# A change to a kernel

A Trainium2 kernel in raw Bass for eight cores. Each change is traced through the code before it is run; then its result is given, and at the end why.

## The inputs

From the reference program:

~~~python
D_MODEL = 1024
BATCH = 1
SEQ = 128
DEPTH = 2
DEC_BATCH = 1
DEC_SEQ = 512
PAST_LEN = 256
GRID_W = 64
HEAD_DIM = 64
RET_HEADS = 4
RWKV_HEADS = 8
MLSTM_HEADS = 4
RET_W = RET_HEADS * HEAD_DIM
RWKV_W = RWKV_HEADS * HEAD_DIM
MLSTM_W = MLSTM_HEADS * HEAD_DIM
MIX_W = RET_W + RWKV_W + MLSTM_W
RWKV_DECAY_RANK = 64
RWKV_A_RANK = 64
RWKV_GATE_RANK = 128
MLSTM_GATES = 2 * 2 * MLSTM_HEADS
RET_IN = 4 * RET_W
RWKV_IN = 3 * RWKV_W + RWKV_DECAY_RANK + RWKV_A_RANK + RWKV_GATE_RANK
MLSTM_IN = 4 * MLSTM_W + MLSTM_GATES
IN_COLS = RET_IN + RWKV_IN + MLSTM_IN
CHUNK = 128
ROPE_BASE = 10000.0
PEER_HEADS = 8
PEER_NKEYS = 128
PEER_EXPERTS = PEER_NKEYS * PEER_NKEYS
PEER_QDIM = 256
PEER_HALF = PEER_QDIM // 2
PEER_TOPK = 16
PEER_BLOCK = 128
DEEPNORM_ALPHA = (2 * DEPTH) ** 0.25
DEEPNORM_BETA = (8 * DEPTH) ** -0.25
LN_EPS = 1e-5
kernel_name = 'hybrid_ret_rwkv7_mlstm_peer_dit_step'
~~~

The reference program's inputs, by name, type and shape, before any split over the cores:

~~~text
x_prompt: float32 [1, 128, 1024]
x_sample: float32 [1, 512, 1024]
c: float32 [1, 1024]
state_ret: float32 [1, 2, 2, 4, 64, 64]
state_rwkv: float32 [1, 2, 2, 8, 64, 64]
state_mlstm_c: float32 [1, 2, 2, 4, 64, 64]
state_mlstm_n: float32 [1, 2, 2, 4, 64]
state_mlstm_m: float32 [1, 2, 2, 4]
c_ctx: float32 [1024]
w_mod: float32 [2, 1024, 6144]
b_mod: float32 [2, 6144]
w_in: float32 [2, 1024, 3856]
w_out: float32 [2, 1024, 1024]
ret_decay: float32 [2, 2, 4]
ret_gn: float32 [2, 2, 256]
rwkv_mu: float32 [2, 1792]
rwkv_w0: float32 [2, 2, 512]
rwkv_w_up: float32 [2, 2, 64, 512]
rwkv_a0: float32 [2, 2, 512]
rwkv_a_up: float32 [2, 2, 64, 512]
rwkv_g_up: float32 [2, 128, 512]
rwkv_kk: float32 [2, 512]
rwkv_ka: float32 [2, 512]
rwkv_rk: float32 [2, 512]
rwkv_gn: float32 [2, 2, 512]
mlstm_conv: float32 [2, 3, 512]
mlstm_gate_bias: float32 [2, 2, 2, 4]
mlstm_gn: float32 [2, 2, 256]
ln1: float32 [2, 2, 1024]
ln2: float32 [2, 2, 1024]
peer_wq: float32 [2, 1024, 2048]
peer_keys: float32 [2, 8, 2, 128, 128]
peer_u: float32 [2, 16384, 1024]
peer_v: float32 [2, 16384, 1024]
~~~

## The kernel

This version passes the check below. Parts that the changes do not touch are left out, as marked.

~~~python
from contextlib import ExitStack
import concourse.bass as bass
from concourse import mybir
P = 128
D_MODEL = 1024
KC = D_MODEL // P
NT = 4
TOK = NT * P
CORES = 8
LAT_CORES = 6
PRE_CORES = CORES - LAT_CORES
OWN_TILES = NT // 2
# ... lines 13 to 16 left out
OWN = 88
DEPTH = 2
HD = 64
CT_RW = 14
CT = CT_RW + 4
COLS = 1 + TOK + 1
IN = TOK
EXPERTS = P * P
TM = 1552
ML_V, ML_O, GATES = 1024, 1280, 1536
TOKEN_PARTS = ((ML_O, 272, 16), (0, 256, 0), (256, 256, 256), (512, 256, 256), (768, 256, 0), (ML_V, 256, 256))
GATE_PART = 0
OWN_CHANNELS = (0, 1, 2, 3, 13, 14, 15)
OWN_COLS = OWN_TILES * P + 16
# ... lines 31 to 58 left out
    def __init__(self, eng, sem, before=0):
        self.eng, self.sem, self.before, self.n = eng, sem, before, 0
    def inc(self, ins):
        self.n += 1
        ins.then_inc(self.sem, 1)
    def sync(self):
        self.eng.wait_ge(self.sem, self.before + self.n)
# ... lines 66 to 68 left out
class Phase:
    def __init__(self, nc, sems):
        self.nc, self.names, self.ctx = nc, sems.split(), ExitStack()
    def __enter__(self):
        self.s = {n: self.ctx.enter_context(self.nc.semaphore(f"{n}_{self.nc.next_id()}")) for n in self.names}
        return self
    def __exit__(self, *a):
        self.ctx.close()
    def sem(self, n):
        return self.s[n]
    def sb(self, name, shape, dt=F32):
        return tile(self.nc, self.ctx, name, shape, dt)
    def meet(self):
        nums = [h.num for h in self.s.values()]
        self.nc.gpsimd.sem_clear(range(min(nums), max(nums) + 1))
        self.nc.all_engine_barrier()
def bc(ap, axis, n):
    v = ap.unsqueeze(axis)
    shape = list(v.shape)
    shape[axis] = n
    return v.to_broadcast(shape)
def tile_cols(t):
    return t * P + 1
def load_all(nc, loads):
    with Phase(nc, "loaded") as ph:
        with nc.Block() as block:
            @block.sync
            def _(sp):
                for to, given in loads:
                    sp.dma_start(to, given).then_inc(ph.sem("loaded"), 16)
                sp.wait_ge(ph.sem("loaded"), 16 * len(loads))
        ph.meet()
def build(nc, D):
    with ExitStack() as ctx:
        def sb(name, shape, dt=F32):
            return tile(nc, ctx, name, shape, dt)
        PS = ctx.enter_context(nc.psum_tensor("PS", [P, 8, 512], F32))
        ident = sb("ident", [P, P])
        ones = sb("ones", [P, P])
        modT = sb("modT", [P, 32])
        scond = sb("scond", [P, KC, 1])
        gcol = sb("gcol", [P, 2, KC])
        keep = sb("keep", [P, NT, 2])
        edge = sb("edge", [P, 1])
# ... lines 113 to 115 left out
        row_loaded = [ctx.enter_context(nc.semaphore(f"row{b}_loaded")) for b in range(BUFS_DENSE + BUFS_OWN)]
# ... lines 117 to 119 left out
        for layer in range(DEPTH):
            last = layer == DEPTH - 1
            src = X if layer else D["x"]
            with ExitStack() as mixer:
                def mb(name, shape, dt=F32):
                    return tile(nc, mixer, name, shape, dt)
                B = {"chan": mb("chan", [P, CT, COLS]),
# ... lines 127 to 169 left out
MOD_W = 2 * D_MODEL
def load_mod(sp, S, D, layer, wm, parts):
    for n in range(KC * len(parts)):
        part, kc = parts[n // KC], n % KC
        if n >= 3:
            sp.wait_ge(S("w_used"), n - 2)
        sp.dma_start(wm[:, n % 3, :], D["w_mod"][layer][kc * P:(kc + 1) * P, part * MOD_W:(part + 1) * MOD_W]).then_inc(S(f"w{n % 3}_loaded"), 16)
def mod_rows(pe, S, PS, scond, ones, bmod, wm, n, bank):
    pe.wait_ge(S(f"w{n % 3}_loaded"), 16 * (n // 3 + 1))
    for c in range(4):
        mm = pe.matmul(PS[0:1, bank + c, :], scond[:, n % KC, :], wm[:, n % 3, c * 512:(c + 1) * 512], start=(n % KC == 0), stop=False)
# ... lines 181 to 189 left out
def load_columns(sp, S, D, layer, M):
    sp.dma_start(M["bmod"][:], D["b_mod"][layer][0:1, 0:MOD_W]).then_inc(S("bias_loaded"), 16)
    load_mod(sp, S, D, layer, M["wm"], (0,))
def make_columns(pe, S, PS, scond, ident, ones, M):
# ... lines 194 to 198 left out
        mm = pe.transpose(PS[:, 4, j:j + 1], M["mrow"][:, j * P:(j + 1) * P], ident[0:1, 0:1])
    mm.then_inc(S("cols_ready"), 1)
def turn_rows(dve, S, PS, modT, M):
    dve.wait_ge(S("rows_ready"), 1)
    dve.tensor_copy(M["mrow"][:], PS[0:1, 0:4, :].rearrange("p b n -> p (b n)")).then_inc(S("rows_kept"), 1)
    keep_columns(dve, S, PS[:, 4, 0:16], modT, 0)
def keep_columns(dve, S, cols, modT, first):
    dve.wait_ge(S("cols_ready"), 1)
    dve.tensor_copy(modT[:, first:first + 16], cols).then_inc(S("mod_ready"), 1)
    dve.wait_ge(S("mod_ready"), 1)
    scale = modT[:, first + 8:first + 16]
    dve.tensor_scalar(scale, scale, 1.0, None, ALU.add).then_inc(S("mod_ready"), 1)
    dve.wait_ge(S("mod_ready"), 2)
def normalise(nc, X, hT, modT, first, PS, ident, nt, hi=None, lo=None, columns=None):
    with Phase(nc, "x_loaded stats_ready var_ready root_ready inv_ready norm_ready turned cols_act cols_dve hi_ready lo_ready " + ("cond_loaded silu_ready " + MOD_COLUMNS if columns else "")) as ph:
        S = ph.sem
        x = ph.sb("nx", [P, nt, D_MODEL])
        xn = ph.sb("nxn", [P, 2, D_MODEL])
        if columns:
            D, scond, ones = columns
# ... lines 219 to 222 left out
        def cols(t):
            return slice(t * P, (t + 1) * P)
        def turned(t, k):
# ... lines 226 to 229 left out
        with nc.Block() as block:
# ... lines 231 to 238 left out
            def _(dve):
# ... lines 240 to 248 left out
                dve.wait_ge(S("root_ready"), 1)
                dve.reciprocal(rs[:, 1, :], rs[:, 0, :]).then_inc(S("inv_ready"), 1)
                dve.wait_ge(S("inv_ready"), 1)
                def norm(t):
                    if t >= 2:
                        dve.wait_ge(S("turned"), t - 1)
                    dve.tensor_scalar(xn[:, t % 2, :], x[:, t, :], mv[:, t, 0:1], rs[:, 1, t:t + 1], ALU.subtract, ALU.mult).then_inc(S("norm_ready"), 1)
                def low_half(t):
                    dve.wait_ge(S("hi_ready"), t + 1)
                    c = cols(t)
                    dve.tensor_tensor(lo[:, :, c], hT[:, :, c], hi[:, :, c].bitcast(F32), ALU.subtract).then_inc(S("lo_ready"), 1)
                for t in range(min(2, nt)):
                    norm(t)
                if columns:
                    turn_rows(dve, S, PS, modT, M)
                for t in range(nt):
                    dve.wait_ge(S("turned"), t + 1)
                    for k in range(HALF_K, KC):
                        dve.tensor_scalar(hT[:, k, cols(t)], turned(t, k), modT[:, first + 8 + k:first + 9 + k], modT[:, first + k:first + k + 1],
                                          ALU.mult, ALU.add).then_inc(S("cols_dve"), 1)
                    if t + 2 < nt:
                        norm(t + 2)
                    if hi is not None and t:
                        low_half(t - 1)
                if hi is None:
# ... lines 274 to 278 left out
            def _(act):
                if columns:
                    act.wait_ge(S("cond_loaded"), 16)
                    act.activation(scond[:], cond[:], ACT.Silu).then_inc(S("silu_ready"), 1)
                    load_rows(act)
                act.wait_ge(S("var_ready"), 1)
                act.activation(rs[:, 0, :], rs[:, 0, :], ACT.Sqrt).then_inc(S("root_ready"), 1)
                for t in range(nt):
                    act.wait_ge(S("turned"), t + 1)
                    for k in range(HALF_K):
                        act.activation(hT[:, k, cols(t)], turned(t, k), ACT.Identity,
                                       scale=modT[:, first + 8 + k:first + 9 + k], bias=modT[:, first + k:first + k + 1]).then_inc(S("cols_act"), 1)
                    if hi is not None:
                        act.wait_ge(S("cols_act"), HALF_K * (t + 1))
                        act.wait_ge(S("cols_dve"), (KC - HALF_K) * (t + 1))
                        act.activation(hi[:, :, cols(t)], hT[:, :, cols(t)], ACT.Copy).then_inc(S("hi_ready"), 1)
                act.wait_ge(S("cols_act"), HALF_K * nt)
            @block.tensor
            def _(pe):
                if columns:
                    pe.wait_ge(S("silu_ready"), 1)
                    make_columns(pe, S, PS, scond, ident, ones, M)
                    pe.wait_ge(S("mod_ready"), 2)
                for t in range(nt):
                    pe.wait_ge(S("norm_ready"), t + 1)
                    for k in range(KC):
                        mm = pe.transpose(turned(t, k), xn[:, t % 2, k * P:(k + 1) * P], ident[:])
                    mm.then_inc(S("turned"), 1)
        ph.meet()
def project_in(nc, D, layer, hh, hl, B, edge, modT, gcol, scond, PS, ident, ones):
    chan, tokm, prm, kkn, gates = B["chan"], B["tokm"], B["prm"], B["kkn"], B["gates"]
    own = layer == DEPTH - 1
    NP, NM = CT + len(TOKEN_PARTS), 2 * KC
    chan_cols = [OWN_COLS if own and i in OWN_CHANNELS else TOK for i in range(CT)]
    width = [P] * CT + [w for _, w, _ in TOKEN_PARTS]
    parts = []
    for i, (at, w, for_all) in enumerate(TOKEN_PARTS):
        for t in range(NT):
            skip = w - for_all if own and t >= OWN_TILES else 0
            if skip < w:
                parts.append((i, t, at, skip, w))
# ... lines 320 to 347 stand in the diff
                sp.dma_start(prm[:], D["prm"][layer]).then_inc(S("prm_loaded"), 16)
                for i in range(NP):
                    if i >= 2:
                        sp.wait_ge(S("split"), i - 1)
                    if i < CT:
                        given = D["w_ch"][layer, i]
                    else:
                        at, w, _ = TOKEN_PARTS[i - CT]
                        given = D["w_tm"][layer][:, :, at:at + w]
                    sp.dma_start(piece(raw, i), given).then_inc(S(f"p{i % 2}_loaded"), 16)
# ... lines 358 to 372 stand in the diff
                    pool.memset(part, 0.0).then_inc(S("zeroed"), 1)
# ... lines 374 to 380 stand in the diff
                    pe.wait_ge(S("squared"), j + 1)
                    if j == 0:
                        pe.wait_ge(S("c_loaded"), 16 * len(loads))
                    for t in range(NT):
# ... lines 385 to 401 stand in the diff
                            mm = pe.matmul(PS[:, i % 2, 0:cols], piece(w, i)[:, k, :], x[:, k, 0:cols], start=(n == 0), stop=(n == 3 * KC - 1))
                            n += 1
# ... lines 404 to 425 stand in the diff
                    if i >= NP:
                        return
                    act.wait_ge(S(f"p{i % 2}_loaded"), 16 * (i // 2 + 1))
                    if i >= 2:
                        if i - 2 < CT:
                            act.wait_ge(S("acc_ready"), i - 1)
                        else:
# ... lines 433 to 475 stand in the diff
                        act.wait_ge(S("gate_in"), 1)
                        for d in range(2):
                            act.activation(lz[:, :, d, :], logf[d], ACT.Abs).then_inc(S("gate_abs"), 1)
                        act.wait_ge(S("gate_abs"), 2)
# ... lines 480 to 573 stand in the diff
SIDES = "solve tok tail z cross av cum".split()
def scan_units(layer):
    if layer < DEPTH - 1:
        return [((0, j, half), (1, NT - 1 - j, half)) for j in range(NT) for half in range(2)]
    lone = [((1, t, 0), (1, t, 1)) for t in range(NT - 1, OWN_TILES - 1, -1)]
    return lone + [((0, j, half), (1, OWN_TILES - 1 - j, half)) for j in range(OWN_TILES) for half in range(2)]
def side_rounds(units):
    order = [(0, n) for n in ("z", "av", "cum")]
    for u in range(len(units)):
        for n in SIDES:
            v = u - 1 if n in ("solve", "tail") else u + 1 if n in ("z", "av", "cum") else u
            if 0 <= v < len(units):
                order.append((v, n))
    order += [(len(units) - 1, n) for n in ("solve", "tail")]
    return {r: i for i, r in enumerate(order)}
def rwkv(nc, D, layer, B, keep, PS, ident, ones):
    with ExitStack() as ctx:
        W = {n: tile(nc, ctx, "r_" + n, s) for n, s in {
            "tri": [P, 2, 2 * P], "masks": [P, 2, 4, P], "lvl": [P, 4, P],
            "lora": [P, 2, 512], "w0": [1, 2, 512], "state": [P, 2, 4, HD]}.items()}
        for n, s in {"s0": [P, 2, P], "bt": [P, 2, P], "kt": [P, 2, P], "KR": [P, 2, 2, P], "GE": [P, 4, 3, P], "L": [P, 4, P], "T": [P, 4, HD],
                     "E": [P, 4, P], "ET": [P, 4, P], "Z": [P, 4, P], "ZT": [P, 4, P], "sg": [P, 2, P], "a": [P, 2, P], "rhn": [P, 4 * HD],
                     "sa": [P, 4 * HD], "eM": [P, 2], "vt": [P, 2, HALF_C], "bk": [P, 2, 2 * HALF_C], "G1": [P, 2, 4, P], "ePC": [P, 2, 2]}.items():
            W[n] = [tile(nc, ctx, f"r_{n}{d}", s) for d in range(2)]
        loads = [(W["tri"][:], D["c_tri"]), (W["masks"][:], D["c_masks"]), (W["lvl"][:], D["c_lvl"]),
                 (W["lora"][:], D["lora"][layer]), (W["state"][:], D["s_rwkv"][layer]), (W["w0"][:], D["w0"][layer])]
        with Phase(nc, "loaded zeroed") as ph:
            with nc.Block() as block:
                @block.sync
                def _(sp):
                    for to, given in loads:
                        sp.dma_start(to, given).then_inc(ph.sem("loaded"), 16)
                    sp.wait_ge(ph.sem("loaded"), 16 * len(loads))
                @block.gpsimd
                def _(pool):
                    zeroed = [W["s0"][0], W["s0"][1], B["Y"], B["la_hist"], B["m_hist"]]
                    for part in zeroed:
                        pool.memset(part[:], 0.0).then_inc(ph.sem("zeroed"), 1)
                    pool.wait_ge(ph.sem("zeroed"), len(zeroed))
            ph.meet()
        rwkv_scan(nc, B, W, PS, ident, ones, keep, scan_units(layer), OWN_TILES if layer == DEPTH - 1 else NT)
def rwkv_scan(nc, B, W, PS, ident, ones, keep, units, out_tiles):
    chan, prm, kkn, Y, hist, state = B["chan"], B["prm"], B["kkn"], B["Y"], B["rwkv_hist"], W["state"]
# ... lines 617 to 621 left out
    with Phase(nc, "dve_step hist_kept " + " ".join(f"{n}{d}" for n in names.split() for d in range(2))) as ph:
        def S(name, d):
            return ph.sem(f"{name}{d}")
        def main(d, b, n=P):
            return PS[:, 4 * d + b, 0:4 * n].rearrange("p (h n) -> p h n", n=n)
        def side(d, at, n):
            return PS[:, 4 * d + 3, at:at + n]
# ... lines 629 to 632 left out
        def where(u, d):
            way, t, half = units[u][d]
            return way, t, half, slice(tile_cols(t), tile_cols(t) + P), t < out_tiles
# ... lines 636 to 640 left out
        with nc.Block() as block:
            @block.tensor
            def _(pe):
                def z_round(u, d):
                    way, t, half, cols, _ = where(u, d)
                    free_side(pe, u, "z", d)
                    c = slice(half * HALF_C, (half + 1) * HALF_C)
                    pe.matmul(side(d, 0, HALF_C), chan[0:64, 12, cols], lora[0:64, way, c], start=True, stop=False)
                    pe.matmul(side(d, 0, HALF_C), ones[0:1, :], W["w0"][0:1, way, c], start=False, stop=True).then_inc(S("side_made", d), 1)
                def av_round(u, d):
                    way, t, half, cols, _ = where(u, d)
                    free_side(pe, u, "av", d)
                    for c in range(2):
                        C = 2 * half + c
                        pe.matmul(side(d, c * P, P), lora[64:128, way, C * P:(C + 1) * P], chan[64:128, 12, cols], start=True, stop=True)
                    for c in range(2):
                        mm = pe.transpose(side(d, HALF_C + c * P, P), chan[:, 8 + 2 * half + c, cols], ident[:])
# ... lines 658 to 670 left out
                def cross_round(u, d):
# ... lines 672 to 674 left out
                    for at, kr, g in ((0, 1, 2), (HALF_C, 0, 1))[:2 if where(u, d)[4] else 1]:
                        for h, j, q, s in HEADS:
                            pe.matmul(side(d, at + h * HD, HD), KR[:, j, kr, :], s0[:, j, (h % 2) * HD:(h % 2 + 1) * HD], start=True, stop=False)
                            mm = pe.matmul(side(d, at + h * HD, HD), GE[:, s, g, :], vt[:, u % 2, h * HD:(h + 1) * HD], start=False, stop=True)
# ... lines 679 to 798 left out
            def _(act):
# ... lines 800 to 802 left out
                def keep_av(u, d):
                    way, t, half, cols, _ = where(u, d)
                    side_is_made(act, u, "av", d)
                    for c in range(2):
                        at = 14 + 4 * way + 2 * half + c
                        act.activation(W["a"][d][:, c, :], side(d, c * P, P), ACT.Sigmoid, bias=prm[:, at:at + 1]).then_inc(S("rate_ready", d), 1)
                    act.activation(W["vt"][d][:, u % 2, :], side(d, HALF_C, HALF_C), ACT.Copy).then_inc(S("side_kept", d), 1)
                def exponents(u, d):
# ... lines 811 to 814 left out
                    act.activation(W["eM"][d][:], both[:, :, 1, first], ACT.Exp, scale=-1.0).then_inc(S("exp_ready", d), 1)
                    act.activation(W["sg"][d][:], both[:, :, 0, :], ACT.Exp, scale=-1.0).then_inc(S("exp_ready", d), 1)
                    act.activation(KR[:, :, 0, :], both[:, :, 0, :], ACT.Exp).then_inc(S("exp_ready", d), 1)
                    act.activation(KR[:, :, 1, :], both[:, :, 1, :], ACT.Exp).then_inc(S("side_kept", d), 1)
                def keep_tok(u, d):
                    side_is_made(act, u, "tok", d)
                    act.activation(W["bk"][d][:, u % 2, :], side(d, 0, 512), ACT.Copy).then_inc(S("side_kept", d), 1)
                def keep_solution(u, d):
                    side_is_made(act, u, "solve", d)
                    act.activation(W["sa"][d][:], side(d, 0, HALF_C), ACT.Copy).then_inc(S("side_kept", d), 1)
# ... lines 825 to 867 left out
            def _(pool):
                def snapshot(u, d):
                    way, _, half, _, _ = where(u, d)
# ... lines 871 to 887 left out
            def _(dve):
                ch = Chain(dve, ph.sem("dve_step"))
                def keys(u, d):
                    way, t, half, cols, _ = where(u, d)
# ... lines 892 to 898 left out
                def features(u, d):
                    way, t, half, cols, _ = where(u, d)
# ... lines 901 to 909 left out
                def start_state(u, d):
                    way, t, half, _, _ = where(u, d)
                    at = NT - 1 - t if way else t
# ... lines 913 to 927 left out
                def begin_inverse(u, d):
                    way = units[u][d][0]
                    rows = PS[:, 4 * d + 1:4 * d + 3, 0:HALF_C].rearrange("p x (j n) -> p x j n", n=P)
                    def turned(i):
# ... lines 932 to 937 left out
                def finish_unit(u, d):
                    way, t, half, _, out = where(u, d)
# ... lines 940 to 954 left out
                def take_cross(u, d):
                    way, t, half, _, out = where(u, d)
# ... lines 957 to 1022 left out
def linear(nc, D, layer, B, keep, PS, ident, ones):
    with ExitStack() as ctx:
        def sb(name, shape, dt=F32):
            return tile(nc, ctx, name, shape, dt)
# ... lines 1027 to 1038 left out
        loads = [(W["cum"][:], D["c_cum"]), (W["negm"][:], D["c_negm"]), (W["dist"][:], D["c_dist"]),
# ... lines 1040 to 1083 left out
def linear_tiles(nc, B, W, PS, ident, ones, keep, step, dirs, tiles):
    chan, tokm, gates, Y = B["chan"], B["tokm"], B["gates"], B["Y"]
# ... lines 1086 to 1095 left out
    with Phase(nc, "cur_ready v_ready qk_turned qk_ready b_ready diag_ready cb_ready logs_ready w_ready s_ready sc_ready "
                   "sct_turned sct_ready out_ready state_ready hist_ready state_read start_read dve_step") as ph:
        S = ph.sem
        with nc.Block() as block:
# ... lines 1100 to 1105 left out
            def _(act):
                for d in dirs:
                    t, c0 = tiles[d], tile_cols(tiles[d])
                    qk, gc, qT, kT = work("qk gc qT kT", d)
# ... lines 1110 to 1133 left out
            def _(dve):
                ch = Chain(dve, S("dve_step"))
                for d in dirs:
                    b, c, gc, diag = work("b c gc diag", d)
                    kept = keep[:, ds(step, 1), d]
# ... lines 1139 to 1144 left out
                for d in dirs:
                    b, c, gl, g, mn, Dm, sm = work("b c gl g mn Dm sm", d)
                    cb = heads(d, 1, P)
# ... lines 1148 to 1160 left out
                for d in dirs:
                    f, sm, ku, qk, cs, SC, Dm = work("f sm ku qk cs SC Dm", d)
# ... lines 1163 to 1176 left out
                for d in dirs:
                    f, num, cs = work("f num cs", d)
# ... lines 1179 to 1201 left out
            def _(pe):
                for d in dirs:
                    gc, qk, kT = work("gc qk kT", d)
# ... lines 1205 to 1243 left out
def mix_out(nc, D, layer, B, src, dst, gcol, PS, ident, ones, sel=None, own_idx=None, own_loaded=None):
    chan, tokm, prm, Y = B["chan"], B["tokm"], B["prm"], B["Y"]
# ... lines 1246 to 1250 left out
    with Phase(nc, SEMS) as ph:
        S = ph.sem
# ... lines 1253 to 1257 left out
        loads = [(W["gup"][:], D["g_up"][layer]), (W["gn"][:], row_bc(D["gn"], layer)), (W["ln"][:], row_bc(D["ln1"], layer)),
                 (W["hsel"][:], D["c_hsel"])]
        x, sq = W["x"], W["sq"]
        with nc.Block() as block:
# ... lines 1262 to 1305 left out
            def _(act):
# ... lines 1307 to 1320 left out
                def second(t):
# ... lines 1322 to 1438 left out
    dve.tensor_scalar(y, y, mv[:, 0:1], mv[:, 3:4], ALU.subtract, ALU.mult).then_inc(S("norm_ready"), 1)
def route(nc, D, layer, hh, hl, PS, ident, nt, picks, slots=None):
    with ExitStack() as ctx:
        iota = tile(nc, ctx, "iota", [P, P])
        with ExitStack() as c2:
# ... lines 1444 to 1448 left out
            with Phase(nc, "e_ready exp_ready slots_ready slots_kept turned dve_step u0_loaded u1_loaded uhi_ready u_split h_ready gelu_ready "
                           "ahead0_stored ahead1_stored ahead2_stored ahead3_stored") as ph:
                K = {n: ph.sb("k_" + n, s, dt) for n, s, dt in (
# ... lines 1452 to 1465 left out
        S = ph.sem
# ... lines 1467 to 1516 left out
        S = ph.sem
# ... lines 1518 to 1533 left out
                pe.sem_inc(S("acc_ready"), 2)
# ... lines 1535 to 1563 left out
                pool.sem_inc(S("split"), 2)
# ... lines 1565 to 1567 left out
                        pool.tensor_tensor(wl[:, b], wt[:, b], wh[:, b].bitcast(F32), ALU.subtract).then_inc(S("split"), 1)
# ... lines 1569 to 1598 left out
    S = ph.sem
# ... lines 1600 to 1683 left out
                ch.inc(dve.tensor_copy(K["at"][:], K["ti"][:]))
# ... lines 1685 to 1714 left out
                ch(dve.tensor_reduce(K["sum"][:], tv[:], AX, ALU.add))
                ch(dve.reciprocal(K["sum"][:], K["sum"][:]))
                dve.tensor_tensor(sl[:, 2, :].rearrange("p (h k) -> p h k", h=8), tv[:], bc(K["sum"][:], 2, TOPK), ALU.mult).then_inc(S("slots_ready"), 1)
# ... lines 1718 to 1751 left out
def spread(nc, D, slots, iota, PS):
    OCT, SETS, BANKS = 8, 4, 7
    ROUNDS = TD // OCT
    QB = NB // 4
    with Phase(nc, "iota_placed first_ready second_ready gated w_ready w_read s0_stored s1_stored") as ph:
        S = ph.sem
# ... lines 1758 to 1812 left out
        S = ph.sem
# ... lines 1814 to 1978 left out
        S = ph.sem
# ... lines 1980 to 2026 left out
        acc = (W["out"], W["sum"][:])[s % 2]
# ... lines 2028 to 2037 left out
        S = ph.sem
        number, index = ph.sb("x_number", [P, P]), ph.sb("x_index", [P, P], U32)
        second, gate = ph.sb("x_second", [P, P]), ph.sb("x_gate", [P, P])
# ... lines 2041 to 2046 left out
        sums = PS[0:OWN, 4:6, :]
# ... lines 2048 to 2119 left out
        S = ph.sem
# ... lines 2121 to 2180 left out
    inc = [(s <= t).astype(float), (s >= t).astype(float)]
# ... lines 2182 to 2233 left out
    rw, ret, mc, mn, mm = [turned(a) for a in state]
# ... lines 2235 to 2259 left out
    ch = np.concatenate([w[..., 1024:2816], w[..., 2816:3328]], -1).reshape(L, KC, P, CT, P)
# ... lines 2261 to 2277 left out
    I = {n: np.asarray(a) for n, a in inputs.items()}
# ... lines 2279 to 2281 left out
    D = {n: nc.dram_tensor(n, a.shape, U32 if n == "c_own" else F32, kind="ExternalInput").ap() for n, a in maps[0].items()}
# ... lines 2283 to 2302 left out
~~~

## The check

Each version is built for the chip and then run in the instruction-level simulator with its race detector on. The run must end, and the outputs must be finite and agree with the reference within bounds. A version can fail by a data race, a semaphore race, a deadlock, NaN or inf, wrong values, a read of memory that it has not written, or a refusal by the build. The simulator fills memory that was never written with NaN and refuses most reads of bytes that still belong to an earlier tile.

## Change 1, to the kernel above

~~~diff
--- before.py
+++ after.py
@@ -320,28 +320,35 @@
     unused = [chan[:, c, 1 + OWN_COLS:COLS - 1] for c in OWN_CHANNELS] + [
         tokm[:, OWN_TILES:NT, at:at + w - for_all] for at, w, for_all in TOKEN_PARTS if for_all < w] if own else []
     KEYS, LOWS, CONVS = range(4, 8), (12, 13), range(CT_RW, CT)
-    SUMS_AFTER, NORM_AFTER = 6, 12
+    SUMS_AFTER, COLS_AFTER, NORM_AFTER = 6, 11, 12
+    turned = [at < 512 for at, _, _ in TOKEN_PARTS]
     def parts_until(i):
         return sum(q[0] < i for q in parts)
-    with Phase(nc, "prm_loaded c_loaded zeroed p0_loaded p1_loaded m0_loaded m1_loaded hi_ready split acc_ready raw_ready taken key_ready squared sums_ready "
-                   "root_wanted root_ready norm_ready spread_ready spread_read silu_done low_done part_ready part_kept summed cols_ready mod_ready "
-                   "gate_in gate_abs gate_exp gate_log dve_step") as ph:
+    def kept(o):
+        mine = turned[parts[o][0]]
+        return ("part_turned" if mine else "part_kept"), sum(turned[q[0]] == mine for q in parts[:o + 1])
+    with Phase(nc, "prm_loaded c_loaded zeroed p0_loaded p1_loaded m0_loaded m1_loaded m2_loaded hi_ready split acc_ready raw_ready raw2_ready mixed taken key_ready squared "
+                   "sums_ready root_wanted root_ready norm_ready spread_ready spread_read silu_done low_done part_ready part_kept part_turned summed mod_kept "
+                   "cols_ready mod_ready gate_in gate_abs gate_exp gate_log dve_step") as ph:
         S = ph.sem
         TW = max(width)
         raw = ph.sb("w_raw", [P, 2, KC * TW])
         hi, lo = ph.sb("w_hi", [P, 2, KC * TW], F32R), ph.sb("w_lo", [P, 2, KC * TW], F32R)
-        wm, acc = ph.sb("wm", [P, 2, MOD_W]), ph.sb("macc", [P, 2, MOD_W])
-        pre, tmp, sq = ph.sb("pre", [P, 2, COLS]), ph.sb("ptmp", [P, 2, TOK]), ph.sb("psq", [P, 2, TOK])
-        turn = ph.sb("turn", [P, 3, NT, 4, 32])
-        cos, sin, gbias, hsel = ph.sb("cos", [P, NT, 32]), ph.sb("sin", [P, NT, 32]), ph.sb("gbias", [P, 16]), ph.sb("hsel", [P, 2])
+        wm, acc = ph.sb("wm", [P, 3, MOD_W]), ph.sb("macc", [P, MOD_W])
+        pre, pre2, sq = ph.sb("pre", [P, 2, COLS]), ph.sb("pre2", [P, 2, COLS]), ph.sb("psq", [P, 2, TOK])
+        turn, half, rest = ph.sb("turn", [P, 4, 4, 32]), ph.sb("half", [P, CT_RW]), ph.sb("rest", [P, CT_RW])
+        cs, gbias, hsel = ph.sb("cs", [P, 2, 2, NT, 32]), ph.sb("gbias", [P, 16]), ph.sb("hsel", [P, 2])
         lz, norm, bcol = ph.sb("lz", [P, NT, 2, 4]), ph.sb("norm", [P, 2, NT, 8]), ph.sb("bcol", [P, 6 * KC])
-        loads = [(cos[:], D["c_cos"]), (sin[:], D["c_sin"]), (gbias[:], D["gbias"][layer]), (hsel[:], D["c_hsel"]), (bcol[:], D["b_modT"][layer])]
+        loads = [(cs[:, 0, 0], D["c_cos"]), (cs[:, 0, 1], D["c_sin"]), (gbias[:], D["gbias"][layer]), (hsel[:], D["c_hsel"]), (bcol[:], D["b_modT"][layer])]
         g4 = gates[:].rearrange("p t (d x h) -> p t d x h", d=2, x=2)
         logf = [g4[:, :, d, 1, :] for d in range(2)]
+        sums = PS[:, 4:8, :].rearrange("p b n -> p (b n)")
         def piece(w, i):
             return w[:, i % 2, 0:KC * width[i]].rearrange("p (k n) -> p k n", k=KC)
         def flat(w, i):
             return w[:, i % 2, 0:KC * width[i]]
+        def taps(c):
+            return [prm[:, 34 + 3 * (c - CONVS[0]) + i:35 + 3 * (c - CONVS[0]) + i] for i in range(3)]
         with nc.Block() as block:
             @block.sync
             def _(sp):
@@ -358,15 +365,16 @@
                     if i == 1:
                         for to, given in loads:
                             sp.dma_start(to, given).then_inc(S("c_loaded"), 16)
-                    n = i - 2
+                    n = i - 1
                     if 0 <= n < NM:
-                        if n >= 2:
-                            sp.wait_ge(S("summed"), n - 1)
+                        if n >= 3:
+                            sp.wait_ge(S("summed"), n - 2)
                         part, kc = 1 + n // KC, n % KC
-                        sp.dma_start(wm[:, n % 2, :], D["w_mod"][layer][kc * P:(kc + 1) * P, part * MOD_W:(part + 1) * MOD_W]).then_inc(S(f"m{n % 2}_loaded"), 16)
+                        sp.dma_start(wm[:, n % 3, :], D["w_mod"][layer][kc * P:(kc + 1) * P, part * MOD_W:(part + 1) * MOD_W]).then_inc(S(f"m{n % 3}_loaded"), 16)
             @block.gpsimd
             def _(pool):
                 pool.memset(pre[:], 0.0).then_inc(S("zeroed"), 1)
+                pool.memset(pre2[:], 0.0).then_inc(S("zeroed"), 1)
                 for c in (0, COLS - 1):
                     pool.memset(chan[:, :, c:c + 1], 0.0).then_inc(S("zeroed"), 1)
                 for part in unused:
@@ -374,7 +382,7 @@
                 for i in range(NP):
                     pool.wait_ge(S("hi_ready"), i + 1)
                     pool.tensor_tensor(flat(lo, i), flat(raw, i), flat(hi, i).bitcast(F32), ALU.subtract).then_inc(S("split"), 1)
-                pool.wait_ge(S("zeroed"), 3 + len(unused))
+                pool.wait_ge(S("zeroed"), 4 + len(unused))
             @block.tensor
             def _(pe):
                 def key_sums(j):
@@ -385,17 +393,22 @@
                         mm = pe.matmul(PS[:, 2, 8 * t + 2 * j:8 * t + 2 * j + 2], sq[:, j % 2, t * P:(t + 1) * P], hsel[:], start=True, stop=True)
                     mm.then_inc(S("sums_ready"), 1)
                 def key_norms(j):
-                    pe.wait_ge(S("norm_ready"), 1)
                     if j:
                         pe.wait_ge(S("spread_read"), j)
                     for t in range(NT):
                         for e in range(2):
                             mm = pe.matmul(PS[e * HD:(e + 1) * HD, 3, t * P:(t + 1) * P], norm[:, 1, t, 2 * j + e:2 * j + e + 1].to_broadcast([P, HD]), ident[:], start=True, stop=True)
                     mm.then_inc(S("spread_ready"), 1)
+                def mod_columns(part):
+                    pe.wait_ge(S("mod_kept"), part + 1)
+                    for j in range(2 * KC):
+                        n = 2 * KC * part + j
+                        mm = pe.matmul(PS[:, 2, 64 + n:65 + n], acc[:, j * P:(j + 1) * P], ones[:, 0:1], start=True, stop=True)
+                    mm.then_inc(S("cols_ready"), 1)
                 for i in range(CT):
                     pe.wait_ge(S("split"), i + 1)
                     if i >= 2:
-                        pe.wait_ge(S("raw_ready"), i - 1)
+                        pe.wait_ge(S("taken"), i - 1)
                     n, cols = 0, chan_cols[i]
                     for k in range(KC):
                         for w, x in ((hi, hh), (hi, hl), (lo, hh)):
@@ -404,22 +417,25 @@
                     mm.then_inc(S("acc_ready"), 1)
                     if 0 <= i - SUMS_AFTER < 4:
                         key_sums(i - SUMS_AFTER)
+                    if i == COLS_AFTER:
+                        pe.wait_ge(S("norm_ready"), 1)
+                        mod_columns(0)
                     if 0 <= i - NORM_AFTER < 4:
                         key_norms(i - NORM_AFTER)
+                pe.wait_ge(S("mod_kept"), 2)
                 for o, (i, t, at, skip, w) in enumerate(parts):
+                    if o == NT:
+                        mod_columns(1)
                     pe.wait_ge(S("split"), CT + i + 1)
                     if o >= 4:
-                        pe.wait_ge(S("part_kept"), o - 3)
+                        name, count = kept(o - 4)
+                        pe.wait_ge(S(name), count)
                     n = 0
                     for k in range(KC):
                         for x, y in ((hh, hi), (hh, lo), (hl, hi)):
                             mm = pe.matmul(PS[:, 4 + o % 4, skip:w], x[:, k, t * P:(t + 1) * P], piece(y, CT + i)[:, k, skip:w], start=(n == 0), stop=(n == 3 * KC - 1))
                             n += 1
                     mm.then_inc(S("part_ready"), 1)
-                pe.wait_ge(S("summed"), NM)
-                for n in range(4 * KC):
-                    mm = pe.matmul(PS[:, 2, 64 + n:65 + n], acc[:, n // (2 * KC), n % (2 * KC) * P:(n % (2 * KC) + 1) * P], ones[:, 0:1], start=True, stop=True)
-                mm.then_inc(S("cols_ready"), 1)
             @block.scalar
             def _(act):
                 def high(i):
@@ -433,43 +449,55 @@
                             act.wait_ge(S("part_ready"), parts_until(i - 2 - CT + 1))
                     act.activation(flat(hi, i), flat(raw, i), ACT.Copy).then_inc(S("hi_ready"), 1)
                 def after(c):
+                    act.wait_ge(S("taken"), c + 1)
                     if c in KEYS:
                         j = c - KEYS[0]
-                        act.wait_ge(S("key_ready"), j + 1)
+                        scale = prm[:, 22 + j:23 + j]
+                        act.activation(kkn[:, j, :], chan[:, c, 1:IN + 1], ACT.Copy, scale=scale).then_inc(S("key_ready"), 1)
                         if j >= 2:
                             act.wait_ge(S("sums_ready"), j - 1)
-                        act.activation(sq[:, j % 2, :], kkn[:, j, :], ACT.Square).then_inc(S("squared"), 1)
+                        act.activation(sq[:, j % 2, :], chan[:, c, 1:IN + 1], ACT.Square, scale=scale).then_inc(S("squared"), 1)
                     elif c in LOWS:
-                        act.wait_ge(S("taken"), c + 1)
                         rows, f = ((slice(0, 64), ACT.Tanh), (slice(0, P), ACT.Sigmoid))[c - LOWS[0]]
                         act.activation(chan[rows, c, 1:IN + 1], chan[rows, c, 1:IN + 1], f).then_inc(S("low_done"), 1)
                     elif c in CONVS:
-                        act.wait_ge(S("taken"), c + 1)
-                        act.activation(chan[:, c, 1:chan_cols[c] + 1], tmp[:, c % 2, 0:chan_cols[c]], ACT.Silu).then_inc(S("silu_done"), 1)
-                def roots():
-                    act.wait_ge(S("root_wanted"), 1)
-                    act.activation(norm[:, 0], norm[:, 0], ACT.Sqrt).then_inc(S("root_ready"), 1)
+                        now = chan[:, c, 1:chan_cols[c] + 1]
+                        act.activation(now, now, ACT.Silu).then_inc(S("silu_done"), 1)
+                def keep_sums(part):
+                    act.wait_ge(S("summed"), KC * (part + 1))
+                    if part:
+                        act.wait_ge(S("cols_ready"), part)
+                    act.activation(acc[:], sums, ACT.Copy).then_inc(S("mod_kept"), 1)
                 high(0)
                 high(1)
-                act.wait_ge(S("zeroed"), 1)
+                act.wait_ge(S("zeroed"), 2)
+                act.wait_ge(S("mixed"), 2)
                 for c in range(CT):
                     act.wait_ge(S("acc_ready"), c + 1)
-                    high(c + 2)
                     if c >= 2:
                         act.wait_ge(S("taken"), c - 1)
-                    act.activation(pre[:, c % 2, 1:1 + chan_cols[c]], PS[:, c % 2, 0:chan_cols[c]], ACT.Copy).then_inc(S("raw_ready"), 1)
+                    cols = chan_cols[c]
+                    left, right = (taps(c)[0], taps(c)[2]) if c in CONVS else (half[:, c:c + 1], None)
+                    act.activation(pre[:, c % 2, 1:1 + cols], PS[:, c % 2, 0:cols], ACT.Copy, scale=left).then_inc(S("raw_ready"), 1)
+                    if right is not None:
+                        act.activation(pre2[:, c % 2, 1:1 + cols], PS[:, c % 2, 0:cols], ACT.Copy, scale=right).then_inc(S("raw2_ready"), 1)
+                    high(c + 2)
                     if c:
                         after(c - 1)
                     if c == SUMS_AFTER + 4:
-                        roots()
+                        act.wait_ge(S("root_wanted"), 1)
+                        act.activation(norm[:, 0], norm[:, 0], ACT.Sqrt).then_inc(S("root_ready"), 1)
+                    if c % KC == 0 and c:
+                        keep_sums(c // KC - 1)
                 after(CT - 1)
-                act.wait_ge(S("zeroed"), 3 + len(unused))
+                act.wait_ge(S("zeroed"), 4 + len(unused))
                 o = 0
                 for i, (at, w, _) in enumerate(TOKEN_PARTS):
                     for t in [q[1] for q in parts if q[0] == i]:
-                        skip = parts[o][3]
-                        act.wait_ge(S("part_ready"), o + 1)
-                        act.activation(tokm[:, t, at + skip:at + w], PS[:, 4 + o % 4, skip:w], ACT.Copy).then_inc(S("part_kept"), 1)
+                        if not turned[i]:
+                            skip = parts[o][3]
+                            act.wait_ge(S("part_ready"), o + 1)
+                            act.activation(tokm[:, t, at + skip:at + w], PS[:, 4 + o % 4, skip:w], ACT.Copy).then_inc(S("part_kept"), 1)
                         o += 1
                     high(CT + i + 2)
                     if i == GATE_PART + 1:
@@ -480,94 +508,93 @@
                         act.activation(lz[:], lz[:], ACT.Exp, scale=-1.0).then_inc(S("gate_exp"), 1)
                         act.wait_ge(S("gate_exp"), 1)
                         act.activation(lz[:], lz[:], ACT.Ln, bias=1.0).then_inc(S("gate_log"), 1)
+                act.wait_ge(S("key_ready"), len(KEYS))
                 act.wait_ge(S("low_done"), 2)
             @block.vector
             def _(dve):
                 ch = Chain(dve, S("dve_step"))
-                def shift(c):
-                    cols = chan_cols[c]
-                    now, t = pre[:, c % 2, 1:cols + 1], tmp[:, c % 2, 0:cols]
-                    ch(dve.tensor_tensor(t, pre[:, c % 2, 0:cols], pre[:, c % 2, 2:cols + 2], ALU.add))
-                    ch(dve.scalar_tensor_tensor(t, t, 0.5, now, ALU.mult, ALU.subtract))
-                    dve.scalar_tensor_tensor(chan[:, c, 1:cols + 1], t, prm[:, c:c + 1], now, ALU.mult, ALU.add).then_inc(S("taken"), 1)
-                    if c in KEYS:
-                        j = c - KEYS[0]
-                        dve.wait_ge(S("taken"), c + 1)
-                        dve.tensor_scalar(kkn[:, j, :], chan[:, c, 1:IN + 1], prm[:, 22 + j:23 + j], None, ALU.mult).then_inc(S("key_ready"), 1)
-                def convolve(c):
-                    cols, t = chan_cols[c], tmp[:, c % 2, 0:chan_cols[c]]
-                    if c - CONVS[0] >= 2:
-                        dve.wait_ge(S("silu_done"), c - CONVS[0] - 1)
-                    f = [prm[:, 34 + 3 * (c - CONVS[0]) + i:35 + 3 * (c - CONVS[0]) + i] for i in range(3)]
-                    ch(dve.tensor_scalar(t, pre[:, c % 2, 0:cols], f[0], None, ALU.mult))
-                    ch(dve.scalar_tensor_tensor(t, pre[:, c % 2, 1:cols + 1], f[1], t, ALU.mult, ALU.add))
-                    dve.scalar_tensor_tensor(t, pre[:, c % 2, 2:cols + 2], f[2], t, ALU.mult, ALU.add).then_inc(S("taken"), 1)
+                def mix(c):
+                    b, cols = c % 2, chan_cols[c]
+                    now = PS[:, b, 0:cols]
+                    right = pre2 if c in CONVS else pre
+                    dve.wait_ge(S("raw_ready"), c + 1)
+                    if c in CONVS:
+                        dve.wait_ge(S("raw2_ready"), c - CONVS[0] + 1)
+                    second = right[:, b, P + 1:P + 2]
+                    ch(dve.tensor_scalar(second, second, edge[:], None, ALU.mult))
+                    ch(dve.scalar_tensor_tensor(now, now, taps(c)[1] if c in CONVS else rest[:, c:c + 1], pre[:, b, 0:cols], ALU.mult, ALU.add))
+                    dve.tensor_tensor(chan[:, c, 1:cols + 1], now, right[:, b, 2:cols + 2], ALU.add).then_inc(S("taken"), 1)
                 def add_mod(n):
-                    dve.wait_ge(S(f"m{n % 2}_loaded"), 16 * (n // 2 + 1))
-                    to, kc = acc[:, n // KC, :], n % KC
+                    dve.wait_ge(S(f"m{n % 3}_loaded"), 16 * (n // 3 + 1))
+                    kc = n % KC
                     if kc == 0:
-                        dve.tensor_scalar(to, wm[:, n % 2, :], scond[:, kc, :], None, ALU.mult).then_inc(S("summed"), 1)
+                        if n:
+                            dve.wait_ge(S("mod_kept"), n // KC)
+                        dve.tensor_scalar(sums, wm[:, n % 3, :], scond[:, kc, :], None, ALU.mult).then_inc(S("summed"), 1)
                     else:
                         dve.wait_ge(S("summed"), n)
-                        dve.scalar_tensor_tensor(to, wm[:, n % 2, :], scond[:, kc, :], to, ALU.mult, ALU.add).then_inc(S("summed"), 1)
-                def key_roots():
+                        dve.scalar_tensor_tensor(sums, wm[:, n % 3, :], scond[:, kc, :], sums, ALU.mult, ALU.add).then_inc(S("summed"), 1)
+                def key_inverses():
                     dve.wait_ge(S("sums_ready"), 4)
                     dve.tensor_scalar(norm[:, 0].rearrange("p t h -> p (t h)"), PS[:, 2, 0:8 * NT], 1e-24, None, ALU.max).then_inc(S("root_wanted"), 1)
-                def key_inverses():
                     dve.wait_ge(S("root_ready"), 1)
                     ch(dve.tensor_scalar(norm[:, 0], norm[:, 0], 1e-12, None, ALU.max))
                     dve.reciprocal(norm[:, 1], norm[:, 0]).then_inc(S("norm_ready"), 1)
                 def scale_keys(j):
                     dve.wait_ge(S("spread_ready"), j + 1)
+                    dve.wait_ge(S("key_ready"), j + 1)
                     dve.tensor_tensor(kkn[:, j, :], kkn[:, j, :], PS[:, 3, :], ALU.mult).then_inc(S("spread_read"), 1)
-                def rotate(i):
-                    at = TOKEN_PARTS[i][0]
-                    qk = tokm[:, :, at:at + 256].rearrange("p t (h z i) -> p t h z i", h=4, z=2)
-                    x1, x2 = qk[:, :, :, 0, :], qk[:, :, :, 1, :]
-                    cb, sbb, r = bc(cos[:], 2, 4), bc(sin[:], 2, 4), [turn[:, n] for n in range(3)]
-                    dve.wait_ge(S("part_kept"), parts_until(i + 1))
-                    ch.inc(dve.tensor_tensor(r[0], x1, cb, ALU.mult))
-                    ch.inc(dve.tensor_tensor(r[1], x2, sbb, ALU.mult))
-                    ch(dve.tensor_tensor(r[2], x1, sbb, ALU.mult))
-                    ch(dve.tensor_tensor(x1, r[0], r[1], ALU.subtract))
-                    ch(dve.tensor_tensor(r[0], x2, cb, ALU.mult))
-                    ch(dve.tensor_tensor(x2, r[0], r[2], ALU.add))
-                    if at:
-                        ch(dve.tensor_scalar(tokm[:, :, at:at + 256], tokm[:, :, at:at + 256], HD ** -0.5, None, ALU.mult))
+                def rotate(o):
+                    i, t, at, _, w = parts[o]
+                    x1, x2 = [PS[:, 4 + o % 4, 0:w].rearrange("p (h z i) -> p h z i", h=4, z=2)[:, :, z, :] for z in range(2)]
+                    to = tokm[:, t, at:at + w].rearrange("p (h z i) -> p h z i", h=4, z=2)
+                    cos, sin = [bc(cs[:, at // 256, z, t, :], 1, 4) for z in range(2)]
+                    r = [turn[:, n] for n in range(4)]
+                    dve.wait_ge(S("part_ready"), o + 1)
+                    ch.inc(dve.tensor_tensor(r[0], x1, cos, ALU.mult))
+                    ch.inc(dve.tensor_tensor(r[1], x2, sin, ALU.mult))
+                    ch.inc(dve.tensor_tensor(r[2], x1, sin, ALU.mult))
+                    dve.tensor_tensor(r[3], x2, cos, ALU.mult).then_inc(S("part_turned"), 1)
+                    ch.sync()
+                    ch.inc(dve.tensor_tensor(to[:, :, 0, :], r[0], r[1], ALU.subtract))
+                    name, count = kept(o)
+                    dve.wait_ge(S(name), count)
+                    ch(dve.tensor_tensor(to[:, :, 1, :], r[3], r[2], ALU.add))
                 dve.wait_ge(S("prm_loaded"), 16)
+                dve.tensor_scalar(half[:], prm[:, 0:CT_RW], 0.5, None, ALU.mult).then_inc(S("mixed"), 1)
+                dve.tensor_scalar(rest[:], prm[:, 0:CT_RW], -1.0, 1.0, ALU.mult, ALU.add).then_inc(S("mixed"), 1)
+                dve.wait_ge(S("mixed"), 2)
                 for c in range(CT):
-                    dve.wait_ge(S("raw_ready"), c + 1)
-                    second = pre[:, c % 2, P + 1:P + 2]
-                    ch(dve.tensor_scalar(second, second, edge[:], None, ALU.mult))
-                    (convolve if c in CONVS else shift)(c)
+                    mix(c)
+                    if 0 <= c - NORM_AFTER < 4:
+                        scale_keys(c - NORM_AFTER)
+                    if c == SUMS_AFTER + 4:
+                        key_inverses()
                     if c < NM:
                         add_mod(c)
-                    if c == SUMS_AFTER + 4:
-                        key_roots()
-                        key_inverses()
-                    if 0 <= c - NORM_AFTER - 1 < 4:
-                        scale_keys(c - NORM_AFTER - 1)
                 dve.wait_ge(S("silu_done"), len(CONVS))
                 ch(dve.tensor_scalar(chan[:, CT - 2:CT, 1:IN + 1], chan[:, CT - 2:CT, 1:IN + 1], HD ** -0.5, None, ALU.mult))
-                dve.wait_ge(S("zeroed"), 3 + len(unused))
+                ch(dve.tensor_scalar(cs[:, 1], cs[:, 0], HD ** -0.5, None, ALU.mult))
+                dve.wait_ge(S("zeroed"), 4 + len(unused))
                 for i in range(len(TOKEN_PARTS)):
                     if i == GATE_PART:
                         dve.wait_ge(S("part_kept"), parts_until(i + 1))
                         dve.tensor_tensor(gates[:], tokm[:, :, GATES:TM], bc(gbias[:], 1, NT), ALU.add).then_inc(S("gate_in"), 1)
-                    elif TOKEN_PARTS[i][0] < 512:
-                        rotate(i)
+                    if turned[i]:
+                        for o in range(parts_until(i), parts_until(i + 1)):
+                            rotate(o)
                     if i == GATE_PART + 2:
                         dve.wait_ge(S("gate_log"), 1)
                         for d in range(2):
                             ch(dve.tensor_scalar(logf[d], logf[d], 0.0, None, ALU.min))
                             ch(dve.tensor_tensor(logf[d], logf[d], lz[:, :, d, :], ALU.subtract))
-                dve.wait_ge(S("cols_ready"), 1)
-                made = PS[:, 2, 64:64 + 4 * KC]
-                dve.tensor_tensor(gcol[:, 0, :], made[:, 0:KC], bcol[:, 2 * KC:3 * KC], ALU.add).then_inc(S("mod_ready"), 1)
-                dve.tensor_tensor(modT[:, 16:32], made[:, KC:3 * KC], bcol[:, 3 * KC:5 * KC], ALU.add).then_inc(S("mod_ready"), 1)
-                dve.tensor_tensor(gcol[:, 1, :], made[:, 3 * KC:4 * KC], bcol[:, 5 * KC:6 * KC], ALU.add).then_inc(S("mod_ready"), 1)
-                dve.wait_ge(S("mod_ready"), 3)
-                ch(dve.tensor_scalar(modT[:, 24:32], modT[:, 24:32], 1.0, None, ALU.add))
+                        dve.wait_ge(S("cols_ready"), 2)
+                        made = PS[:, 2, 64:64 + 4 * KC]
+                        dve.tensor_tensor(gcol[:, 0, :], made[:, 0:KC], bcol[:, 2 * KC:3 * KC], ALU.add).then_inc(S("mod_ready"), 1)
+                        dve.tensor_tensor(modT[:, 16:32], made[:, KC:3 * KC], bcol[:, 3 * KC:5 * KC], ALU.add).then_inc(S("mod_ready"), 1)
+                        dve.tensor_tensor(gcol[:, 1, :], made[:, 3 * KC:4 * KC], bcol[:, 5 * KC:6 * KC], ALU.add).then_inc(S("mod_ready"), 1)
+                        dve.wait_ge(S("mod_ready"), 3)
+                        ch(dve.tensor_scalar(modT[:, 24:32], modT[:, 24:32], 1.0, None, ALU.add))
         ph.meet()
 HALF_C = 2 * P
 HEADS = [(h, h // 2, slice(64 * (h % 2), 64 * (h % 2) + 64), 2 * (h % 2) + h // 2) for h in range(4)]
~~~

### Trace

1. Hunks in order.
   - Names: `COLS_AFTER` 11, the list `turned`, `kept(o)`, and semaphores m2_loaded, raw2_ready, mixed, part_turned and mod_kept.
   - Buffers: wm goes from 2 to 3 slots, macc from 2 to 1. ptmp becomes pre2, turn shrinks, cos and sin become `cs`, and half and rest are new. `sums` is PSUM banks 4-7.
   - sync: wm ring of 3, n = i-1.
   - gpsimd: a memset of pre2, so `zeroed` totals 4+len(unused).
   - PE: bank 0/1 reuse waits on `taken`, `mod_columns` runs in two parts, and tokens wait through `kept`.
   - ACT: scaled copies to pre and pre2, kkn and sq from chan, `keep_sums`, and turned parts skipped.
   - DVE: `mix` works in PSUM, `add_mod` goes into PSUM, `rotate` runs per part from PSUM, and gcol/modT come earlier.

2. Space per partition: wm +8192, macc -8192, pre2 against ptmp +16, turn 6144 to 2048, cs +1024, half and rest +112. The total falls.

3. Is the token-shift algebra kept? The old form is now + mu*(0.5(l+r) - now). The new one has half = 0.5mu and rest = -mu+1, with pre = half*PS, then now*rest + pre[left] + pre[right]. These are equal. For conv, taps 0 and 2 go through pre and pre2 and tap 1 is applied to PSUM. Equal again.

4. The edge mask formerly covered token 128 in every use. Now non-conv masks its left and right uses, while conv masks only the right use, through pre2. With edge = 1 nothing changes. With edge = 0 the output at token 127 still gets zero from its right, while outputs 128 and 129 change. The lines defining edge are left out. The mask sits at a tile end, and the old code left tokens past 129 unmasked, which suggests that tokens after 128 are padding on such cores. Nothing printed contradicts that; a small risk stays.

5. Banks 0/1. ACT reads bank c%2 after `acc_ready` c+1. DVE waits `raw_ready` c+1, and for conv `raw2_ready` c-13, before writing `now`. PE at i waits `taken` i-1, meaning mix(i-2) is done. At i=2: taken 1. At i=17: taken 16. Each bank has one user at a time. Operands: the scalar_tensor_tensor has one PSUM tensor and one SBUF tensor, and so does the tensor_tensor; fp32 writes to PSUM are legal.

6. The pre and pre2 slots: ACT at c waits `taken` c-1, so mix(c-2) has finished reading. Border columns 0 and 513 are zero from the two memsets, and ACT waits `zeroed` 2 first, the two memsets being first on the pool queue. In the last layer c=14 reads pre2 column 273, which is zeroed.

7. Are half, rest and prm ready for ACT? `act.wait_ge(S("mixed"), 2)` follows DVE's `prm_loaded` wait, and both increments are DVE's only ones. Closed.

8. Mod ring. sp at i=4 loads n=3 into slot 0 after `summed` 1, so add_mod(0) is done. The last, n=15 at i=16, waits summed 13. DVE waits m{n%3} at 16*(n//3+1): n=15 needs m0 at 96, and m0 takes n=0,3,...,15, six loads. Correct.

9. `sums`. add_mod(7) brings summed to 8. ACT at c=8 waits 8, copies to acc, mod_kept 1. add_mod(8) waits mod_kept 1. ACT at c=8 before that needs taken 8 and sums_ready 2; PE gives the latter at i=7, so there is no cycle. At c=16 ACT waits summed 16 and cols_ready 1. PE's mod_columns(0) at i=11 needs norm_ready, which DVE gives at c=10 with ACT's root at c=10; ACT's needs there (acc_ready 11, taken 10, p0 load 12 behind split 11) are met before PE's block at i=11. PE waits mod_kept 2 before part 0 writes bank 4. Closed by that line.

10. Bank 2: key sums are read by DVE before norm_ready, and mod_columns(0) comes after it. mod_columns(1) comes at o=4, and DVE reads columns 64:96 only after cols_ready 2. start=True clears bits, not data, so part 0's sixteen columns survive. Index n = 16*part+j matches the old mapping.

11. Keys. ACT writes kkn after taken c+1, and squares chan with the same scale. sq[j%2] reuse waits sums_ready j-1. PE key_sums(0) at i=6 needs squared 1 from after(4) at ACT c=5. scale_keys(j) now runs at DVE c=12+j and waits spread_ready j+1, made by PE at i=12+j, which itself needs taken 11+j and spread_read j. For j=3: PE i=15 needs taken 14, split 16 and spread_read 3, all earlier. The removed norm_ready wait in key_norms is covered by the wait at i=11. DVE's key_ready wait orders kkn.

12. `kept`, full layer: o=0..3 give part_kept 1..4, o=4..11 part_turned 1..8, o=12 part_kept 5. PE at o=8 waits part_turned 1, at o=16 part_kept 5, at o=23 kept(19), part_kept 12. In the last layer the turned parts are o=4..9 (2+4), and the same function counts them. part_turned hangs on the fourth read. The Trainium skill's PSUM page states that the Vector queue is strict FIFO, and the VectorE page that a next op starts only after the previous pipe empties, with exceptions for starting early. The four reads of one bank finish in stream order, so the last completion covers them.

13. rotate: x1, cos, r[n] and the output half are all [P,4,32], each product with one PSUM input. ch.sync covers r0..r2, and the wait on the kept count covers r3. The closing `ch(` waits both outputs before turn is reused. For at=256, cs[:,1] is scaled by HD**-0.5, replacing the old final multiply. cs loads reach DVE through c_loaded on PE and sums_ready. Last-layer tiles 2-3 of the part at 0 stay zero from the memset, which rotation would also have kept zero.

14. Token-stage cycles: ACT at i=1 waits part_ready 8, which needs mod_kept 2, part_kept 1..4 and split 20; then gate_in, given by DVE at i=0. DVE at i=2 waits gate_log and cols_ready 2; PE gives the latter at o=4. No cycle.

15. ACT operands: Copy with a per-partition scale on SBUF or PSUM. The Trainium skill's ScalarE page gives ACTIVATE scale as an immediate or pointer, though it notes special operand handling for Copy, so a builder refusal is a small unknown. Silu in place is elementwise. ACT's 2048-element PSUM read is below the 4K limit.

16. Phase end: key_ready 4 is waited on, `zeroed` 4+len(unused) matches the memsets, and mixed, mod_kept and part_turned all have waiters for their final values.

17. Weighing: no fault was found. The riskiest access is the accumulation in banks 4-7 before token parts use them, closed by `pe.wait_ge(S("mod_kept"), 2)`. Residual doubt lies in the edge mask on conv channels and the Copy scale. The forecast is a pass.

Verdict before the run: it passes the check (chance of passing: 85 in 100).

### Result

The version passed the check. It also gave the right result on a Trainium2 chip.

## Why change 1 passed

A near version failed with a data race:

~~~text
RaceCondition: Single-core race (core 0)
READ(pre_429) without proper synchronization with prior op WRITE(pre_429) which is DVE instruction #44, but this READ is only synchronized with DVE instructions through #43.
Prior Instruction I-1980 : DVE TensorScalarPtr wait:S[raw_ready_398]>=1 out=[dt.float32@pre_429_set+129:[[1028, 128], [1, 1]]] in=[dt.float32@pre_429_set+129:[[1028, 128], [1, 1]], dt.float32@edge_55_set:[[1, 128], [1, 1]]] op0=AluOpType.mult reverse0=False op1=AluOpType.bypass reverse1=False apply_transpose=False is_tensor_scalar_addr=False is_scalar_tensor_tensor=False is_tensor_tensor_scan=False negate_second_output=False  update:S[dve_step_423]++1
[cut]
~~~

From that version to this one:

~~~diff
--- before.py
+++ after.py
@@ -522,5 +522,5 @@
                         dve.wait_ge(S("raw2_ready"), c - CONVS[0] + 1)
                     second = right[:, b, P + 1:P + 2]
-                    ch.inc(dve.tensor_scalar(second, second, edge[:], None, ALU.mult))
+                    ch(dve.tensor_scalar(second, second, edge[:], None, ALU.mult))
                     ch(dve.scalar_tensor_tensor(now, now, taps(c)[1] if c in CONVS else rest[:, c:c + 1], pre[:, b, 0:cols], ALU.mult, ALU.add))
                     dve.tensor_tensor(chan[:, c, 1:cols + 1], now, right[:, b, 2:cols + 2], ALU.add).then_inc(S("taken"), 1)
~~~

The easiest place to break is the edge mask in `mix`. For channels below 14, `right` is `pre`, so `second` is column 129 of the slot. The next Vector instruction reads `pre[:, b, 0:cols]`, with `cols` 512 or 272, so it includes column 129.

The line that keeps this right is `ch(dve.tensor_scalar(second, second, edge[:], None, ALU.mult))`. `Chain`'s call is left out. Its counterpart `ch.inc` only increments, and the near run indicates that the call also waits.

The near version has `ch.inc` on that line. The message names the mask at `pre_429_set+129` as Vector instruction #44, started by `raw_ready_398` at 1, so c=0. It reports a READ ordered only through #43. The reader's own line is cut, but elimination leaves the `scalar_tensor_tensor`: in this phase only the Vector instructions of `mix` read `pre`, and the final `tensor_tensor` comes after the wait of that instruction's own `ch(...)`. Conv channels mask `pre2`, which the middle instruction does not read.

The deciding rule is in the skill page on VectorE: the DRAIN does not make a same-engine read-after-write safe. The message applies the same rule.

The trace in hindsight. The forecast was right, but no step tested the pair that the near version breaks. Step 5 covers the cross-engine waits and step 6 the borders and slots. Neither asks what orders the mask before the read of column 129. Step 17 names banks 4-7 instead.

Step 4 is false in "The mask sits at a tile end": column P+1 holds token 128, the first of tile 1. Its "outputs 128 and 129 change" holds for conv only. Non-conv changes 128 alone, since 129 still reads the masked left value. Its padding argument is a guess about left-out lines. The pass shows only that the outputs stay within bounds.

The result settles step 15's doubt: the build accepts Copy with a per-partition scale. The other counts recompute as stated.

To carry over. When an in-place edit of one column is followed on VectorE by an instruction whose slice covers that column, check that a completion wait, and not only an increment, stands between them.
